# A change to a kernel

A Trainium2 kernel in Tile. Each change is traced through the code before it is run; then its result is given, and at the end why.

## The inputs

From the reference program:

~~~python
D_MODEL = 2048
BATCH = 1
SEQ = 512
DEPTH = 1
BRANCH_WIDTH = 1024
N_BRANCH = 3
A_HEADS = 8
A_KV_HEADS = 2
A_HEAD_DIM = 128
A_WIDTH = A_HEADS * A_HEAD_DIM
IDX_HEADS = 16
IDX_DIM = 64
TOPK_MAX = 256
IDX_SCALE = (IDX_DIM ** -0.5) * (IDX_HEADS ** -0.5)
A_SCALE = A_HEAD_DIM ** -0.5
B_HEADS = 8
B_Q_RANK = 512
B_KV_RANK = 256
B_NOPE = 128
B_ROPE = 64
B_QK_DIM = B_NOPE + B_ROPE
B_V = 128
B_WIDTH = B_HEADS * B_V
B_SCALE = B_QK_DIM ** -0.5
ROPE_THETA = 10000.0
N_MEM = 256
C_HEADS = 4
C_HEAD_DIM = 256
C_WIDTH = C_HEADS * C_HEAD_DIM
C_SCALE = C_HEAD_DIM ** -0.5
REL_BUCKETS = 32
REL_MAX_DIST = 128
Q_BLOCK = 128
EPS = 1e-6
IN_SIZES = (
    A_WIDTH,
    A_KV_HEADS * A_HEAD_DIM,
    A_KV_HEADS * A_HEAD_DIM,
    A_WIDTH,
    IDX_HEADS * IDX_DIM,
    IDX_DIM,
    IDX_HEADS,
    B_Q_RANK,
    B_KV_RANK,
    B_ROPE,
    B_WIDTH,
    C_WIDTH,
    C_WIDTH,
    N_BRANCH * D_MODEL,
)
IN_WIDTH = int(sum(IN_SIZES))
_drawn_inputs = setup_inputs
def setup_inputs(seed: int = 0) -> dict:
    key = jax.random.key(seed)
    ks = jax.random.split(key, 24)
    f32 = jnp.float32
    def nrm(k, shape, fan_in):
        return jax.random.normal(k, shape, f32) * (fan_in ** -0.5)
    def gain(k, shape):
        return 1.0 + 0.02 * jax.random.normal(k, shape, f32)
    x = jax.random.normal(ks[0], (BATCH, SEQ, D_MODEL), f32)
    mem = jax.random.normal(ks[1], (BATCH, N_MEM, D_MODEL), f32)
    positions = jnp.broadcast_to(jnp.arange(SEQ, dtype=jnp.int32)[None, :], (BATCH, SEQ))
    rel_bias = 0.5 * jax.random.normal(ks[2], (REL_BUCKETS, A_HEADS), f32)
    return {
        "x": x,
        "mem": mem,
        "positions": positions,
        "rel_bias": rel_bias,
        "norm_g": gain(ks[3], (DEPTH, D_MODEL)),
        "mem_norm_g": gain(ks[4], (DEPTH, D_MODEL)),
        "w_in": nrm(ks[5], (DEPTH, D_MODEL, IN_WIDTH), D_MODEL),
        "a_q_norm_g": gain(ks[6], (DEPTH, A_HEAD_DIM)),
        "a_k_norm_g": gain(ks[7], (DEPTH, A_HEAD_DIM)),
        "b_q_lat_norm_g": gain(ks[8], (DEPTH, B_Q_RANK)),
        "b_kv_lat_norm_g": gain(ks[9], (DEPTH, B_KV_RANK)),
        "w_b_uq": nrm(ks[10], (DEPTH, B_Q_RANK, B_HEADS * B_QK_DIM), B_Q_RANK),
        "w_b_ukv": nrm(ks[11], (DEPTH, B_KV_RANK, B_HEADS * (B_NOPE + B_V)), B_KV_RANK),
        "b_q_norm_g": gain(ks[12], (DEPTH, B_QK_DIM)),
        "b_k_norm_g": gain(ks[13], (DEPTH, B_QK_DIM)),
        "w_mem_kv": nrm(ks[14], (DEPTH, D_MODEL, 2 * C_WIDTH), D_MODEL),
        "c_q_norm_g": gain(ks[15], (DEPTH, C_HEAD_DIM)),
        "c_k_norm_g": gain(ks[16], (DEPTH, C_HEAD_DIM)),
        "w_branch": nrm(ks[17], (DEPTH, N_BRANCH, BRANCH_WIDTH, D_MODEL), BRANCH_WIDTH),
        "w_out": nrm(ks[18], (DEPTH, D_MODEL, D_MODEL), D_MODEL),
    }
def setup_inputs(seed=0):
    import zlib
    import numpy as np
    out = dict(_drawn_inputs(seed))
    spreads = {}
    factors = {'norm_g': 8.0,
     'mem_norm_g': 8.0,
     'a_q_norm_g': 8.0,
     'a_k_norm_g': 8.0,
     'b_q_lat_norm_g': 8.0,
     'b_kv_lat_norm_g': 8.0,
     'b_q_norm_g': 8.0,
     'b_k_norm_g': 8.0,
     'c_q_norm_g': 8.0,
     'c_k_norm_g': 8.0}
    for name, (base, spread) in spreads.items():
        noise = np.random.default_rng([zlib.crc32(name.encode()), seed]).standard_normal(out[name].shape)
        drawn = base * np.exp(spread * noise) if base else spread * noise
        out[name] = __import__('jax').numpy.asarray(drawn.astype(out[name].dtype))
    for name, factor in factors.items():
        out[name] = (out[name] * factor).astype(out[name].dtype)
    return out
~~~

## The kernel

This version passes the check below. Parts that the changes do not touch are left out, as marked.

~~~python
import math
from contextlib import ExitStack, contextmanager
import numpy as np
import concourse.bass as bass
import concourse.tile as tile
from concourse import mybir
from concourse._compat import with_exitstack
F32 = mybir.dt.float32
F32R = mybir.dt.float32r
BF = mybir.dt.bfloat16
I32 = mybir.dt.int32
AF = mybir.ActivationFunctionType
# ... lines 13 to 16 left out
P = 128
# ... lines 18 to 20 left out
KT = D // P
# ... lines 22 to 60 left out
        self.wrote, self.read = {}, {}
# ... lines 62 to 74 left out
        src = 1
# ... lines 76 to 147 left out
        self.plan.read[t.tensor.name] = {"slot": self.free(tag, bufs)}
# ... lines 149 to 203 left out
class Kern:
    LOOK = 3
# ... lines 206 to 226 left out
    def split(self, hi, lo, src, gain=None):
        nc = self.nc
        if gain is None:
            nc.scalar.activation(hi, src, AF.Copy)
            nc.vector.tensor_tensor(lo, src, hi, op=OP.subtract)
        else:
            nc.scalar.activation(hi, src, AF.Copy, scale=gain)
            nc.vector.scalar_tensor_tensor(lo, src, gain, hi, op0=OP.mult, op1=OP.subtract)
    def split_in_turn(self, hi, lo, src, gain=None):
        nc = self.nc
        if gain is None:
            nc.scalar.activation(hi, src, AF.Copy)
            yield [hi]
            nc.vector.tensor_tensor(lo, src, hi, op=OP.subtract)
        else:
            nc.scalar.activation(hi, src, AF.Copy, scale=gain)
            yield [hi]
            nc.vector.scalar_tensor_tensor(lo, src, gain, hi, op0=OP.mult, op1=OP.subtract)
# ... lines 245 to 257 left out
    def strassen_jobs(self, ci, c):
# ... lines 259 to 263 left out
        if isinstance(w, dict):
            order = [("P1", kb) for kb in range(nkb)]
            for ps in (("P2",), ("P5", "P6", "P7"), ("P4", "P3")):
                order += [(p, kb) for kb in range(nkb) for p in ps]
            return [dict(c=c, kb=kb, p=p, sh=sh, first=kb == 0 and p in ("P1", "P5", "P6", "P7"),
                         last=kb == nkb - 1, raws=[w[p](kb)], cols=512) for p, kb in order]
# ... lines 270 to 282 left out
    def stream(self):
        nc = self.nc
        mm = nc.tensor.matmul
        tt = nc.vector.tensor_tensor
        jobs = []
        for ci, c in enumerate(self.chunks):
            jobs += self.jobs_of(ci, c)
        for jb in jobs:
# ... lines 291 to 293 left out
        for ji, jb in enumerate(jobs):
            jb["lids"] = []
            for r in jb["raws"]:
# ... lines 297 to 299 left out
                elif "kp" in jb["c"]:
                    tag = "wraw" if nstr % 6 < 3 else "sraw"
                    nstr += 1
                elif jb["c"].get("early"):
                    tag = "wraw" if ji % 7 < 3 else "mraw"
# ... lines 305 to 312 left out
        st = dict(nload=0, nprep=0, lo=[])
# ... lines 314 to 331 left out
                    nc.sync.dma_start(r, l["src"]())
                raw[st["nload"]] = r
                st["nload"] += 1
                most -= 1
        def done(*ids):
            for i in ids:
                loads[i]["done"] = True
                raw.pop(i)
            load_some(99)
        def new_pair():
            return [self.wp.tile([P, 2, 512], F32R, name=n, tag=n, bufs=4) for n in ("whi", "wlo")]
        def flush():
            while st["lo"]:
                st["lo"].pop(0)["f"]()
        def tick():
            for x in st["lo"]:
                x["wait"] -= 1
            if st["lo"] and st["lo"][0]["wait"] <= 0:
                flush()
        self.tick = tick
        def halves(jb, src, w, ids=(), now=False):
            h, l = new_pair()
            h, l = h[:, :, :w], l[:, :, :w]
            nc.scalar.activation(h, src, AF.Copy)
            flush()
            jb["hl"] = (h, l)
            def low():
                tt(l, src, h, op=OP.subtract)
                done(*ids)
            st["lo"].append(dict(f=low, wait=1 if "kp" in jb["c"] else 2, job=st["nprep"]))
            if now:
                flush()
        def prep(jb):
            c, w = jb["c"], jb["cols"]
            if "kp" not in c or jb["ready"]:
                i, = jb["lids"]
                halves(jb, raw[i][:, :, :w], w, [i])
                return
            g, sh, p, kb = jb["g"], jb["sh"], jb["p"], jb["kb"]
            if p == "P1":
                g["ids"] = jb["lids"]
                g["11"], g["12"], g["22"] = [raw[i][:, :, :w] for i in jb["lids"]]
                halves(jb, g["11"], w, now=True)
                tt(g["11"], g["12"], g["11"], op=OP.subtract)
            elif p == "P5":
                if kb == 0:
                    sh["T2"] = self.gp.tile([P, c["kp"], 512], F32, name="T2", tag="t2")
                tt(sh["T2"][:, 2 * kb:2 * kb + 2, :w], g["22"], g["11"], op=OP.subtract)
                halves(jb, g["11"], w, g["ids"][:1])
            elif p == "P6":
                tt(g["12"], g["22"], g["12"], op=OP.subtract)
                done(g["ids"][2])
                halves(jb, sh["T2"][:, 2 * kb:2 * kb + 2, :w], w)
                self.flags.add("P6 made")
            elif p == "P7":
                halves(jb, g["12"], w, g["ids"][1:2])
            elif p == "P2":
                g["ids"] = jb["lids"]
                g["21"], g["22"] = [raw[i][:, :, :w] for i in jb["lids"]]
                t2 = sh["T2"][:, 2 * kb:2 * kb + 2, :w]
                tt(t2, g["21"], t2, op=OP.subtract)
                halves(jb, g["21"], w, g["ids"][:1])
            elif p == "P4":
                halves(jb, sh["T2"][:, 2 * kb:2 * kb + 2, :w], w)
            else:
                halves(jb, g["22"], w, g["ids"][1:2])
        def prep_upto(n):
            while st["nprep"] < min(n, len(jobs)):
                jb = jobs[st["nprep"]]
                if "kp" in jb["c"] and not jb["ready"] and not {"hops", "%s made" % jb["p"]} & self.flags:
                    return
                load_some(99)
                prep(jb)
                st["nprep"] += 1
        for f in self.first_loads:
            f()
            load_some(1)
        yield "boot"
        def wait(need):
            return any(n and n not in self.flags for n in (need if isinstance(need, tuple) else (need,)))
# ... lines 412 to 420 stand in the diff
            need = c["need"]
            if callable(need):
                need = need(jb["p"], jb["kb"]) if strassen else need(jb["k"])
            while wait(need) or jb["first"] and wait(c.get("start")):
                yield "stall"
            if st["lo"] and st["lo"][0]["job"] <= ji:
                flush()
            wh, wl = jb["hl"]
            if strassen:
                sets, kb, p = jb["sh"], jb["kb"], jb["p"]
                if jb["first"]:
                    if c.get("pre") and p == "P1":
                        c["pre"]()
                    ring = (self.pg, self.pn)[(self.turn + (p in ("P6", "P7"))) % 2]
                    sets[p] = [ring.bank([P, 512]) for _ in range(2)]
                    if p == "P7":
                        self.turn += 1
                banks = sets[dict(P2="P1", P4="P7", P3="P5").get(p, p)]
                fresh = p in ("P1", "P6", "P7", "P5")
                op = c["ops"][p]
                for t in range(2):
                    for kk in range(2):
                        k = 2 * kb + kk
                        for x, (a, b) in enumerate(((0, wh), (0, wl), (1, wh))):
                            mm(banks[t][:, :jb["cols"]], op(a, k, t), b[:, kk], start=fresh and k == 0 and x == 0,
                               stop=jb["last"] and kk == 1 and x == 2, skip_group_check=True)
                        if jb["ready"] and kk == 0:
                            yield
                    if jb["last"]:
                        c["sinks"](p, t, sets)
                    if t == 0:
                        yield
                jb.pop("hl")
                if ji + 1 < len(jobs) and jobs[ji + 1].get("c") is not c:
                    self.flags.add("strassen %d" % self.chunks.index(c))
                yield
                continue
            if jb["first"]:
                if c.get("pre"):
                    c["pre"]()
                ring = c.get("ring") or self.pg
                ring = ring() if callable(ring) else ring
                c["ps"] = [ring.bank([P, 512]) for _ in range(c["nb"])]
            acts = [c["act"](jb["k"] + kk) for kk in range(2)]
            self.backlog = self.CLEAR if jb["last"] and "gates" in self.flags else self.BACKLOG
            order = [(kk, b) for kk in range(2) for b in range(c["nb"])]
            if jb["first"] or jb["last"]:
                order.sort(key=lambda x: x[1])
            if ji == 0:
                for x, (a, w) in enumerate(((0, wh), (1, wh), (0, wl))):
                    for kk, b in order:
                        mm(c["ps"][b], acts[kk][a][:, b * P:(b + 1) * P], w[:, kk], start=kk == x == 0, stop=False)
                        yield
                jb.pop("hl")
                continue
            for kk, b in order:
                k = jb["k"] + kk
                ah, al = acts[kk]
                s, e = k == 0, k == c["nk"] - 1
                p = c["ps"][b]
                if c["mode"] == "tm":
                    n = c["cols"]
                    sl = slice(b * P, (b + 1) * P)
                    mm(p[:, :n], ah[:, sl], wh[:, kk, :n], start=s, stop=False)
                    mm(p[:, :n], ah[:, sl], wl[:, kk, :n], start=False, stop=False)
                    mm(p[:, :n], al[:, sl], wh[:, kk, :n], start=False, stop=e)
                else:
                    m = min(P, c["cols"] - b * P)
                    sl = slice(b * P, b * P + m)
                    mm(p[:m], wh[:, kk, sl], ah, start=s, stop=False)
                    mm(p[:m], wh[:, kk, sl], al, start=False, stop=False)
                    mm(p[:m], wl[:, kk, sl], ah, start=False, stop=e)
                if e:
                    c["evac"](b, p)
                if (kk, b) == order[-1]:
                    jb.pop("hl")
                    if c.get("post") and e:
                        c["post"]()
                yield
    SLACK = (500.0, 300.0)
    SLACK_PE = (2000.0, 900.0)
    GAP = 3
    BOOT = 3
    WARM = (28, 24)
    REST = 4
    BACKLOG = 4500.0
    CLEAR = 1500.0
    backlog = BACKLOG
    def defer(self, f, last, gap=1):
        self.kept += [f] + [lambda: None] * (gap - 1)
        if last:
            self.later, self.kept = self.later + self.kept, []
    def run(self, main, threads):
        live = [dict(gen=g, wait=()) for g in threads]
        def when(th):
            w = th["wait"]
            if isinstance(w, str):
                return 0.0 if w in self.flags else None
            late = "gates" in self.flags
            return self.plan.ready(w or (), self.SLACK[late], self.SLACK_PE[late])
        def step(th):
            try:
                th["wait"] = next(th["gen"])
            except StopIteration:
                live.remove(th)
        def sweep():
            for th in list(live):
                for _ in range(4):
                    c = self.plan.clock
                    t = when(th)
                    if t is None or t > c["pe"] or max(c["dve"], c["act"]) > c["pe"] + self.backlog:
                        break
                    step(th)
                    if th not in live or th["wait"] is None:
                        break
        def force():
            c = [(when(th), i) for i, th in enumerate(live) if when(th) not in (None, math.inf)]
            if self.later:
                self.later.pop(0)()
                return
            assert c, "deadlock %s %s" % (sorted(self.flags), [(th["gen"].__name__, th["wait"]) for th in live])
            t, i = min(c)
            self.plan.clock["pe"] = max(self.plan.clock["pe"], t)
            step(live[i])
        for r in main:
            if r == "boot":
                for _ in range(self.BOOT):
                    step(live[0])
            elif r == "stall":
                force()
            else:
                self.tick()
                if self.later:
                    self.later.pop(0)()
                sweep()
        while live:
            force()
    def setup(self):
        nc, A = self.nc, self.A
        cp = self.cp
        jp = self.wp.tile([P, 2, 512], I32, name="jp", tag="ev", bufs=4)[:, 0, :P]
        nc.gpsimd.iota(jp, pattern=[[1, P]], base=0, channel_multiplier=-1)
        self.ident = cp.tile([P, P], F32, name="ident")
        cp.tile([P, 24], F32, name="rest")
        warm = cp.tile([P, 1], F32, name="warm")
        nc.vector.memset(warm, 0.0)
        nc.scalar.activation(warm, warm, AF.Copy)
        nc.vector.tensor_scalar(self.ident, jp, 0.0, None, op0=OP.is_equal)
        self.identb = cp.tile([P, P], BF, name="identb")
        nc.vector.tensor_scalar(self.identb, jp, 0.0, None, op0=OP.is_equal)
        self.idle(self.WARM[0])
        self.mneg = cp.tile([P, P], F32, name="mneg")
        nc.vector.tensor_scalar(self.mneg, jp, 0.0, NEG, op0=OP.is_gt, op1=OP.mult)
        self.mlow = cp.tile([P, P], F32, name="mlow")
        nc.vector.tensor_scalar(self.mlow, jp, 0.0, LOW, op0=OP.is_gt, op1=OP.mult)
        self.mnegb = cp.tile([P, P], BF, name="mnegb")
        nc.vector.tensor_copy(self.mnegb, self.mneg)
    def idle(self, n):
        bank = self.pas[1].bank([P, 512])
        for _ in range(n):
            self.nc.tensor.matmul(bank[:, :P], self.identb, self.identb, start=True, stop=True)
    def small_loads(self):
        nc, A, cp = self.nc, self.A, self.cp
        self.cst = cp.tile([P, 33], F32, name="cst")
        nc.gpsimd.dma_start(self.cst, A["consts"])
        def col(name, src, n):
            t = cp.tile([P, n], F32, name=name)
            nc.gpsimd.dma_start(t, src.rearrange("o (n p) -> p (o n)", p=P),)
            return t
        self.g_x = col("g_x", A["norm_g"], KT)
        self.g_aq = col("g_aq", A["a_q_norm_g"], 1)
        self.g_ak = col("g_ak", A["a_k_norm_g"], 1)
        self.g_bl = col("g_bl", A["b_q_lat_norm_g"], 4)
        self.g_bk = col("g_bk", A["b_kv_lat_norm_g"], 2)
        self.g_bqn = col("g_bqn", A["b_q_norm_g"][:, :P], 1)
        self.g_bkn = col("g_bkn", A["b_k_norm_g"][:, :P], 1)
        self.g_cq = col("g_cq", A["c_q_norm_g"], 2)
        self.g_ck = col("g_ck", A["c_k_norm_g"], 2)
        self.g_bqr = cp.tile([P, 64], F32, name="g_bqr")
        nc.gpsimd.dma_start(self.g_bqr, A["b_q_norm_g"][:, P:].to_broadcast([P, 64]))
        self.g_bkr = cp.tile([P, 64], F32, name="g_bkr")
        nc.gpsimd.dma_start(self.g_bkr, A["b_k_norm_g"][:, P:].to_broadcast([P, 64]))
    def rotary_tables(self, pool):
        nc, A, cp = self.nc, self.A, self.cp
        pos = A["positions"]
        pi = pool.tile([P, NT], I32, name="pos_i")
        nc.gpsimd.dma_start(pi, pos.rearrange("o (n p) -> p (o n)", p=P))
        pf = pool.tile([P, NT], F32, name="pos_f")
        nc.vector.tensor_copy(pf, pi)
        n = NT * 32
        ang = pool.tile([P, NT, 32], F32, name="ang")
        nc.vector.tensor_tensor(ang, bc(pf, [P, NT, 32], 2), bc(self.cst[:, 1:33], [P, NT, 32], 1),
                                op=OP.mult)
        k = pool.tile([P, NT, 32], F32, name="rk")
        kh = pool.tile([P, NT, 32], F32, name="rkh")
        kl = pool.tile([P, NT, 32], F32, name="rkl")
        M = 12582912.0
        nc.vector.tensor_scalar(k, ang, 1.0 / (2 * math.pi), M, op0=OP.mult, op1=OP.add)
        nc.vector.tensor_scalar(k, k, M, None, op0=OP.subtract)
        nc.vector.tensor_scalar(kh, k, M * 4096.0, M * 4096.0, op0=OP.add, op1=OP.subtract)
        nc.vector.tensor_tensor(kl, k, kh, op=OP.subtract)
        two_pi = 2 * math.pi
        c1 = float(np.float32(round(two_pi * 2 ** 9) / 2 ** 9))
        c2 = float(np.float32(round((two_pi - c1) * 2 ** 21) / 2 ** 21))
        c3 = float(np.float32(two_pi - c1 - c2))
        r = ang
        for c in (c1, c2, c3):
            for kk in (kh, kl):
                nc.vector.scalar_tensor_tensor(r, kk, -c, r, op0=OP.mult, op1=OP.add)
        pi_f = float(np.nextafter(np.float32(math.pi), np.float32(0)))
        nc.vector.tensor_scalar(r, r, pi_f, -pi_f, op0=OP.min, op1=OP.max)
        self.sin = cp.tile([P, NT, 32], F32, name="sin")
        self.cos = cp.tile([P, NT, 32], F32, name="cos")
        nc.scalar.activation(self.sin, r, AF.Sin)
        nc.vector.tensor_scalar(k, r, -1.0, None, op0=OP.mult)
        nc.vector.tensor_tensor(k, r, k, op=OP.max)
        nc.vector.tensor_scalar(k, k, -1.0, math.pi / 2, op0=OP.mult, op1=OP.add)
        nc.scalar.activation(self.cos, k, AF.Sin)
    def sum_squares(self, pool, xs, dst):
        nc = self.nc
        junk = pool.tile([P, 1024], BF, name="junk", tag="junk")
        parts = pool.tile([P, 4], F32, name="parts", tag="parts", bufs=2)
        for i, x in enumerate(xs):
            nc.scalar.activation(junk[:, :x.shape[1]], x, AF.Square, accum_out=parts[:, i:i + 1])
            yield
            yield
        nc.vector.tensor_reduce(dst, parts[:, :len(xs)], axis=AX.X, op=OP.add)
    def turn_tokens(self, n, src, half, gain, name, boot=False):
        nc = self.nc
        per = 4 // n
        prev = None
        def finish():
            k0, pt = prev
            ks = range(k0, k0 + per)
            ps = [pt[:, k - k0].rearrange("p a b -> p (a b)") for k in ks]
            for k, x in zip(ks, ps):
                nc.scalar.activation(half(k)[0], x, AF.Copy, scale=gain[:, k:k + 1])
            for k, x in zip(ks, ps):
                nc.vector.scalar_tensor_tensor(half(k)[1], x, gain[:, k:k + 1], half(k)[0], op0=OP.mult,
                                               op1=OP.subtract)
                self.flags.add("%s%d" % (name, k))
# ... lines 662 to 669 stand in the diff
                nc.tensor.transpose(pt[:, k - k0, t], x, self.ident)
            if prev:
# ... lines 672 to 685 stand in the diff
        yield from self.turn_tokens(2, lambda t, k: (xs[k // 4][:, t, k % 4 * P:(k % 4 + 1) * P], xs[k // 4]),
                                    lambda k: (hi[:, k], lo[:, k]), self.g_m, "mem", True)
        self.flags.add("mem")
        ss = pool.tile([P, 2], F32, name="m_ss")
        v = pool.tile([P, 2], F32, name="m_v")
        for t in range(2):
            yield from self.sum_squares(pool, [x[:, t] for x in xs], ss[:, t:t + 1])
        yield
        nc.vector.tensor_scalar(v, ss, 1.0 / D, EPS, op0=OP.mult, op1=OP.add)
        self.rsqrt(pool, self.mem_rs, v, 2)
    def x_thread(self, pool):
        nc = self.nc
        src = self.A["x"][0]
        yield "mem"
        xs = []
        ss = pool.tile([P, NT], F32, name="x_ss")
        rs = pool.tile([P, NT], F32, name="x_rs")
        v = pool.tile([P, NT], F32, name="x_v")
        for t in range(NT):
            xs.append([])
            for q in range(2):
                x = pool.tile([P, 1024], F32, name="px", tag="px", bufs=8)
                nc.sync.dma_start(x, src[t * P:(t + 1) * P, q * 1024:(q + 1) * 1024])
                xs[t].append(x)
                for _ in range(self.REST):
                    yield
        self.small_loads()
        for t in range(NT):
            yield xs[t]
            yield from self.sum_squares(pool, xs[t], ss[:, t:t + 1])
        yield [ss]
        nc.vector.tensor_scalar(v, ss, 1.0 / D, EPS, op0=OP.mult, op1=OP.add)
        self.rsqrt(pool, rs, v, NT)
        for t in range(NT):
            for x in xs[t]:
                nc.vector.tensor_scalar(x, x, rs[:, t:t + 1], None, op0=OP.mult)
                yield
        yield from self.turn_tokens(NT, lambda t, k: (xs[t][k // 8][:, k % 8 * P:(k % 8 + 1) * P], xs[t][k // 8]),
                                    self.act_h, self.g_x, "x")
        self.flags.add("x")
        self.rotary_tables(pool)
        yield "iq0 begun"
        self.open_gates()
    def spill_tile(self, key, nb, cols):
        t = self.dp.tile([P, nb, cols], F32, name="sp_" + key)
        self.sp[key] = t
        return t
    def stage(self):
        return self.wp.tile([P, 2, 512], F32, name="stage", tag="ev", bufs=4)
    def to_dram(self, key, nb, cols, scale=None, sums=()):
        nc = self.nc
        dt = self.spill_tile(key, nb, cols)
        box = {}
        def evac(b, p):
            if b % 2 == 0:
                box["st"] = self.stage()
            st = box["st"]
            src, dst = p[:, :cols], st[:, b % 2, :cols]
            sc = 1.0 if scale is None else scale()[:, b:b + 1]
            if b % 2 == 0:
                nc.scalar.activation(dst, src, AF.Copy, scale=sc)
            else:
                if scale is None:
                    nc.vector.tensor_copy(dst, src)
                else:
                    nc.vector.tensor_scalar(dst, src, sc, None, op0=OP.mult)
                nc.gpsimd.dma_start(dt[:, b - 1:b + 1], st[:, :, :cols])
            if b == nb - 1:
                self.flags.add(key)
            def squares():
                for c0, c1, d in sums:
                    junk = self.wp.tile([P, 512], BF, name="junk", tag="junk")
                    nc.scalar.activation(junk[:, :c1 - c0], st[:, b % 2, c0:c1], AF.Square, accum_out=d(b))
                if b == nb - 1:
                    self.flags.add(key + " sums")
            if sums:
                self.defer(squares, b == nb - 1)
        return evac
    def silu_to_dram(self, key):
        nc = self.nc
        dt = self.spill_tile(key, 4, 512)
        box = {}
        def evac(b, p):
            if b % 2 == 0:
                box["st"] = self.stage()
# ... lines 771 to 776 left out
    def latent_thread(self):
        nc = self.nc
        yield "gates"
        for i, (key, n, gain, (hi, lo)) in enumerate((("bcq", 512, self.g_bl, self.cqT),
# ... lines 781 to 785 left out
            for half in range(n // 256):
                raw = self.lp.tile([P, NT, 256], F32, name="lraw", tag="lraw")
                nc.gpsimd.dma_start(raw, self.sp[key][:, :, half * 256:half * 256 + 256])
                if half == 0:
# ... lines 790 to 794 left out
                for k in range(2 * half, 2 * half + 2):
# ... lines 796 to 800 left out
                    self.split(hi[:, k], lo[:, k], pt, gain[:, k:k + 1])
# ... lines 802 to 819 left out
        tt(x, src, bc(g, [P, NT, 64], 1), op=OP.mult)
# ... lines 821 to 826 left out
    def softmax(self, pool, blocks, scale, tag, act, bank):
# ... lines 828 to 830 left out
        for i, (_, ps) in enumerate(blocks):
            nc.vector.tensor_reduce(st[:, 0, i:i + 1], ps, axis=AX.X, op=OP.max, negate=True)
        nc.vector.tensor_tensor(st[:, 1], st[:, 0], scale, op=OP.mult)
        yield [st]
        for i, (pr, ps) in enumerate(blocks):
            nc.scalar.activation(pr, ps, AF.Exp, bias=st[:, 1, i:i + 1], scale=scale[:, i:i + 1],
# ... lines 837 to 840 left out
        for i, (pr, _) in enumerate(blocks):
# ... lines 842 to 1051 left out
    def b_part(self, x):
# ... lines 1053 to 1056 left out
        for h in range(8):
# ... lines 1058 to 1066 left out
            for t in tiles:
# ... lines 1068 to 1070 left out
                for i, (a, b) in enumerate(((qh, kh), (qh, kl), (ql, kh), (qs, rh), (qs, rl))):
# ... lines 1072 to 1082 left out
            if x == 0:
                halves = [til([P, 3, P], F32R, "p" + y) for y in "hl"]
# ... lines 1085 to 1087 left out
            elif x == 1:
                if h:
                    yield "B2 %d" % (h - 1)
                self.b_pair = [til([P, NT, 2, P], F32R, "p" + y) for y in "hl"]
# ... lines 1092 to 1095 left out
                continue
# ... lines 1097 to 1107 left out
            for b in range(m):
                i0 = 0 if b < m - 1 else 1
                if x:
                    hl = [y[:, b, i0:] for y in halves]
                else:
                    hl = [y[:, 2 * b:2 + b] for y in halves]
                for i, (v, y) in enumerate(((vh, hl[0]), (vh, hl[1]), (vl, hl[0]))):
# ... lines 1115 to 1123 left out
    def idx_thread(self, apre, kpool):
        nc = self.nc
        yield "gates"
        with self.slots("ipool") as pool:
# ... lines 1128 to 1154 left out
            def finish(pd, t, hs):
                S = (t + 1) * P
                n = len(hs)
                r = pool.tile([P, 512], F32, name="i_r", tag="i_r")
                nc.scalar.activation(r[:, :n * S], pd[:, :n * S], AF.Relu)
                self.pm.release(pd)
                yield [r]
                for i, h in enumerate(hs):
                    x = r[:, i * S:(i + 1) * S]
                    if h == 0:
                        nc.vector.tensor_scalar(sc[t], x, iw[:, t, 0:1], None, op0=OP.mult)
                    else:
                        nc.vector.scalar_tensor_tensor(sc[t], x, iw[:, t, h:h + 1], sc[t], op0=OP.mult, op1=OP.add)
            for hp in range(8):
# ... lines 1169 to 1188 left out
                for t, hs in ((1, (0, 1)), (2, (0,)), (2, (1,)), (3, (0,)), (3, (1,))):
# ... lines 1190 to 1192 left out
                    for i, a in enumerate(hs):
# ... lines 1194 to 1197 left out
                    yield from finish(pd, t, [2 * hp + a for a in hs])
# ... lines 1199 to 1237 left out
    def a_prepare(self):
# ... lines 1239 to 1290 left out
        for g in range(2):
            kk = akv[:, :, g * P:(g + 1) * P]
            nc.vector.tensor_tensor(kk, kk, bc(rs[:, :, 8 + g], [P, NT, P], 2), op=OP.mult)
# ... lines 1294 to 1304 left out
    def a_bias(self, t, bm):
# ... lines 1306 to 1313 left out
        def add(pb, b, jq):
            js = slice(jq * 8, jq * 8 + 8)
            bs = slice(b * P, (b + 1) * P)
            m = self.mask[t][:, bs].rearrange("p (s g) -> p s g", s=4)[:, :, js]
            m = bc(m, [P, 4, 4, 8], 1)
            dst = [bm[g][:, :, bs].rearrange("p h (s g) -> p h s g", s=4)[:, :, :, js] for g in range(2)]
            part = [[pb[:, :, i, 4 * g:4 * g + 4].rearrange("p g h s -> p h s g") for i in range(2)]
                    for g in range(2)]
            for g in range(2):
                nc.vector.tensor_tensor(dst[g], part[g][0], m, op=OP.add)
            for g in range(2):
                nc.vector.tensor_tensor(dst[g], part[g][1], dst[g], op=OP.add)
            self.pm.release(pb)
# ... lines 1327 to 1332 left out
        for x, (b, jq) in enumerate(steps):
            st = ahead.pop(0)
# ... lines 1335 to 1346 left out
    def a_heads(self, t, g, j):
# ... lines 1348 to 1364 left out
        pt = ring.bank([P, 2, P])
# ... lines 1366 to 1377 left out
        for i in range(2):
            yield [qh, ql, ring]
            pg = ring.bank([P, 512])
            for n, (x, y) in enumerate(((qh, kh), (qh, kl), (ql, kh))):
# ... lines 1382 to 1409 left out
        for b in range(t + 1):
            for n, (x, y) in enumerate(((vh, ph), (vh, pl), (vl, ph))):
# ... lines 1412 to 1447 left out
    def h_ops_thread(self):
# ... lines 1449 to 1456 left out
        for g in range(2):
# ... lines 1458 to 1460 left out
            for x, (j, i) in enumerate(blocks):
                hi, lo = [y[:, :, 256 * i:256 * i + 256] for y in self.h[2 * j + g]]
                tt(r[:, x], hi, lo, op=OP.add)
# ... lines 1464 to 1489 left out
    def strassen_chunk(self, w, to, final=None, done=None, tail=False, n=512):
# ... lines 1491 to 1500 left out
        def sinks(p, t, sets):
# ... lines 1502 to 1505 left out
            elif p == "P6":
# ... lines 1507 to 1509 left out
            elif p == "P7":
# ... lines 1511 to 1519 left out
            elif p == "P2":
# ... lines 1521 to 1531 left out
            elif p == "P4":
# ... lines 1533 to 1536 left out
            elif p == "P3":
# ... lines 1538 to 1591 left out
    def t_thread(self):
        nc = self.nc
        self.w_sums = {}
        first = min(i for i, x in enumerate(self.chunks) if "kp" in x)
        for c in range(2):
# ... lines 1597 to 1606 left out
            for x, adds in enumerate(([("T1", b[0, 1]), ("T3", b[1, 1])],
# ... lines 1608 to 1616 left out
    def u_place(self, k, name):
        return self.hp[0].tile([P, 4, T], F32R, name=name, tag="h%s%d" % ("hl"[k % 2], k // 2))
    def u_tile(self, k):
        return self.u_place(k, "u").rearrange("p (x k) t -> p x k t", x=2)
    def u_thread(self):
        nc = self.nc
        self.u = {}
        for n in (2, 1, 0):
# ... lines 1625 to 1627 left out
            if n == 2:
                yield "z half"
# ... lines 1630 to 1665 left out
    def branch_chunk(self, i, n, c):
# ... lines 1667 to 1691 left out
                def add():
                    nc.vector.tensor_tensor(m, box["m"][b // 2][:, b % 2], g, op=OP.add)
# ... lines 1694 to 1701 left out
        def post():
# ... lines 1703 to 1714 left out
            def halves(d):
                pt = box[d]
                nc.scalar.activation(taken(d)[1], pt.rearrange("p (t x) -> p t x", t=NT), AF.Copy, scale=0.5)
                hi, lo = self.m_op(pair, "A2" if odd else "A1")
                src = pt if odd else pt[:, :256]
                nc.scalar.activation(hi[:, d], src, AF.Copy, scale=0.5)
                nc.vector.scalar_tensor_tensor(lo[:, d], src, 0.5, hi[:, d], op0=OP.mult, op1=OP.subtract)
# ... lines 1722 to 1724 left out
            def sums(d):
# ... lines 1726 to 1732 left out
                for n, x in (("E", e), ("O", o)):
                    hi, lo = [y[:, d].rearrange("p (t x) -> p t x", t=NT) for y in self.m_op(pair, n)]
                    self.split(hi, lo, x)
# ... lines 1736 to 1747 left out
            for x, s in enumerate(steps):
# ... lines 1749 to 1757 left out
    def out_chunk(self, c):
# ... lines 1759 to 1770 left out
        def sinks(p, t, sets):
# ... lines 1772 to 1776 left out
            elif p == "P6":
# ... lines 1778 to 1781 left out
            elif p == "P7":
# ... lines 1783 to 1795 left out
            elif p == "P4":
                tt(at(1, 0), sets["P7"][t], at(1, 0), op=OP.add)
                put(1, 0, t)
            elif p == "P3":
# ... lines 1800 to 1826 left out
    def build(self):
        ctx, tc, A = self.ctx, self.tc, self.A
        self.flags, self.sp, self.chunks, self.later, self.kept = set(), {}, [], [], []
# ... lines 1830 to 1886 left out
        self.h = [[self.hp[q // 2].tile([P, 4, T], F32R, name="h%s%d" % (x, q)) for x in "hl"] for q in range(4)]
# ... lines 1888 to 1900 left out
        for c in range(4):
# ... lines 1902 to 1904 left out
            self.chunk(wm[:, c * 512:(c + 1) * 512], KT, 512, lambda k: (memh[:, k], meml[:, k]), "tm", 2,
                       self.to_dram(key, 2, 512, lambda: self.mem_rs, sums), lambda k: "mem%d" % (k + 1))
            self.chunks[-1]["early"] = True
        def z_chunk(n, c):
            col = (AZ, BZ, CZ)[n] + c * 512
            act = self.act_h
            if n == 1 and c == 1:
                act = lambda k: (k == 8 and self.flags.add("z half"), self.act_h(k))[1]
# ... lines 1913 to 1957 left out
        for i, n in enumerate((2, 1, 0)):
# ... lines 1959 to 1963 left out
        self.g_m = self.cp.tile([P, KT], F32, name="g_m")
        g_rows = self.cp.tile([KT, P], F32, name="g_rows")
        self.mem_in = [sp.tile([P, 2, 512], F32, name="px", tag="px", bufs=8) for _ in range(4)]
        src = A["mem"][0].rearrange("(t p) d -> p t d", p=P)
# ... lines 1968 to 1974 left out
        def gains():
            pt = self.pb.bank([P, KT])
            self.nc.tensor.transpose(pt, g_rows, self.ident[:KT, :KT])
            self.nc.scalar.activation(self.g_m, pt, AF.Copy)
# ... lines 1979 to 1988 left out
_INS = ["x", "mem", "positions", "rel_bias", "norm_g", "mem_norm_g", "w_in", "a_q_norm_g", "a_k_norm_g",
# ... lines 1990 to 2004 left out
~~~

## The check

Each version is built for the chip and then run in the instruction-level simulator with its race detector on. The run must end, and the outputs must be finite and agree with the reference within bounds. A version can fail by a data race, a semaphore race, a deadlock, NaN or inf, wrong values, a read of memory that it has not written, or a refusal by the build. The simulator fills memory that was never written with NaN and refuses most reads of bytes that still belong to an earlier tile. Tile gives a tile its slot at its first write; tiles of one tag take their slots in the order in which the code first writes them, while other ready work may be reordered; a deadlock over slots is found when the kernel is built. The race detector takes semaphore waits and drains, with what follows from them, as order. Queue order serves between TensorE's matmuls and transposes, except in the row-tile case below; on another engine it does not order a compute instruction's write after an earlier compute instruction's read, whatever the distance. It also counts as data races, when nothing orders them, two engines on one PSUM bank and 32-partition quadrant, reads included; two matmuls from different row tiles of one tiling mode into one bank and quadrant; and two Pool instructions in which different Q7 cores both read or both write the same 16 partitions, the cores being counted from each operand's start partition. A wait on an engine's compute instruction covers its earlier compute instructions. Most reads of SBUF or PSUM bytes last written under another tensor's name are refused, padding included.

## Change 1, to the kernel above

~~~diff
--- before.py
+++ after.py
@@ -412,9 +412,9 @@
         for ji, jb in enumerate(jobs):
             c = jb["c"]
             strassen = "kp" in c
-            prep_upto(ji + 1 + min(self.LOOK, max(ji - 1, 0)))
-            if ji:
-                self.flags.add("second block")
+            prep_upto(ji + 1 + (min(ji, 1) if ji < 7 else self.LOOK))
+            if ji < 8:
+                self.flags.add("job %d" % ji)
             while st["nprep"] <= ji:
                 yield "stall"
                 prep_upto(ji + 1)
@@ -662,8 +662,8 @@
         for i, k0 in enumerate(range(0, KT, per)):
             ring = (self.pa, self.pb)[i % 2]
             blocks = [(k, t) + src(t, k) for k in range(k0, k0 + per) for t in range(n)]
-            if boot and i == 2:
-                yield "second block"
+            if boot and i > 1:
+                yield "job %d" % (i - 1)
             yield [x[3] for x in blocks] + [ring]
             pt = ring.bank([P, per, n, P])
             for k, t, x, _ in blocks:
@@ -672,14 +672,15 @@
                 yield [prev[1]]
                 finish()
             prev = (k0, pt)
-            if boot and i < 2:
+            if boot:
                 if i == 0:
                     self.idle(self.WARM[1])
                 yield [pt]
                 finish()
                 prev = None
-        yield [prev[1]]
-        finish()
+        if prev:
+            yield [prev[1]]
+            finish()
     def mem_thread(self, pool, hi, lo):
         nc = self.nc
         xs = self.mem_in
~~~

### Trace

1. Diff by hunk.
 - `stream`: look-ahead becomes `min(ji, 1) if ji < 7 else self.LOOK`. This touches `whi`/`wlo` (4 slots each) and the raw weight tags. Flag `second block` is replaced by flags `job 0` to `job 7`.
 - `turn_tokens`, the wait: with `boot`, blocks `i > 1` wait on `job i-1`. The banks are those of `self.pa` and `self.pb`.
 - `turn_tokens`, the body: with `boot`, every block finishes at once and `prev` goes back to None. The tail is guarded by `if prev:`.

2. Look-ahead. `prep_upto` targets before: ji=0 gives 1, 1 gives 2, 2 gives 4, 3 gives 6, 4 gives 8. After: 0 gives 1, 1 gives 3, 2 gives 4, 6 gives 8, 7 gives 11. Can more than four pairs be needed? At ji=7, jobs 7, 8, 9 and 10 hold pairs, which is four, and pair 10 takes the slot of job 6, whose matmuls are already issued. No excess.

3. Is `wl` written before its matmul? `halves` calls `flush()` before it appends a new `low`, so at most one stays pending. At ji=1, prep of job 2 flushes the low part of job 1. At ji=0, `st["lo"][0]["job"] <= ji` holds with 0 <= 0 and flushes. At ji=7 only job 10 is pending. Each `wl` is written before its matmul.

4. Raw loads. Early jobs use `wraw` for `ji % 7 < 3`, else `mraw`. At ji=1 job 2 is prepared, whose load is the third of `wraw`. Job 10 reuses the class of job 3, whose `done` ran long before. The gate inside `load_some` is left out; the printed order gives no cycle.

5. Can the new flags deadlock? For memory tokens `n=2`, `per=2`, `KT=16`, so blocks i=0..7 have k0=0,2,...,14. The memory chunk has `need` equal to `"mem%d" % (k + 1)`; job ji has k=2*ji and needs `mem(2*ji+1)`, set by block ji. Block 2 waits on `job 1`, set on entering job 1. Block 7 waits on `job 6`. When job 7 stalls for `mem15`, `job 6` is already set and `force` can step the thread. The flags close in order. Whether a left-out line still waits on `second block` cannot be told.

6. `prev` and banks. With `boot`, `prev = (k0, pt)`, `yield [pt]`, `finish()`, `prev = None`; `if prev:` is false in the next block and after the loop. Without `boot`, the last block is still finished by the guarded tail. Each bank is read before the thread moves on, so fewer banks are alive than before. The transposes go to the bank first and the reads follow under Tile's own waits. Nothing opens here.

7. What follows the last block in `mem_thread`? It sets `mem`, runs `sum_squares` for t=0 and t=1, does a bare `yield`, then `tensor_scalar(v, ss, ...)` and `self.rsqrt(pool, self.mem_rs, v, 2)`. This is the write of `mem_rs`. Who reads it? The chunk's evacuation, `to_dram(key, 2, 512, lambda: self.mem_rs, sums)`, evaluates `scale()[:, b:b + 1]` and issues `nc.scalar.activation(dst, src, AF.Copy, scale=sc)`. No flag in `need` names `mem_rs`; its order rests on how far the thread has come in the trace.

8. Count of steps. `sum_squares` over four tiles yields twice per tile, so 8 per t and 16 in all, plus the bare `yield`: 17 yields of None. In `sweep`, `th["wait"] is None` breaks after one step, so each costs one ordinary yield of the stream. `force` steps without such a yield, but while the stream runs only when it stalls.

9. Supply after the change. Block 7 cannot start before `job 6` is set, at the start of job 6. The chunk has nb=2, so `order` has four entries, one yield each: job 6 gives 4. Job 7 is the last with k=14,15, sorted by b to (0,0), (1,0), (0,1), (1,1). The first evacuation is at (1,0), where k=15 makes `e` true, before that entry's yield. So at most 4+1=5 sweeps lie between the start of block 7 and the first read of `mem_rs`, against 17 bare yields.

10. Could a stall supply the rest? In job 7 the loop `while wait(need)` ends once `mem15` is in the flags, which `finish` sets before the sums begin. Memory jobs need no preparation flag, so the `nprep` loop does not stall. No printed `start` belongs to this chunk. The stalls end before `rsqrt`.

11. Check against the passing code. There the blocks from i=2 were free once job 1 was entered. Jobs 1 to 6 give 24 yields and job 7 one more, 25 in all; 17 bare yields leave about 8 for blocks 2 to 7, which take up to four timed steps per sweep. That is feasible there, and the new flags remove exactly that lead.

12. Consequence. The ScalarE evacuation of job 7 for b=0 is traced with `self.mem_rs[:, 0:1]` as scale while nothing has written `mem_rs`. Tile orders a read after writes traced earlier; a write traced later can only become a write after that read. The tile has no written bytes at that point.

13. Weighing. Flags, pairs, banks and the `prev` guard close. The remaining fault is the read of `mem_rs` ahead of `rsqrt`, and it does not depend on timing, since even the most favourable sweep count is 5. Left-out chunk construction could reorder the first jobs, which is the remaining doubt. The forecast is a read of memory that was never written, met at the first memory chunk's evacuation.

Verdict before the run: it reads memory that it has not written, or goes out of bounds (chance of passing: 17 in 100).

### Result

The version read memory that it had not written, or went out of bounds.

~~~text
RuntimeError: Attempt to read data for sbuf tensor mem_rs_135 (id: 13) accessed memory that's uninitialized
~~~

## Trying a fix

Steps 7 to 12 found this fault: `mem_rs_135` (id: 13) is the `self.mem_rs` that the job 7 evacuation passes as scale before `self.rsqrt` is traced. The repair chosen here makes the last job of each memory chunk wait for that write; its `need` is the place, because stalls step the thread.

~~~diff
--- before.py
+++ after.py
@@ -695,4 +695,5 @@
         nc.vector.tensor_scalar(v, ss, 1.0 / D, EPS, op0=OP.mult, op1=OP.add)
         self.rsqrt(pool, self.mem_rs, v, 2)
+        self.flags.add("mem rs")
     def x_thread(self, pool):
         nc = self.nc
@@ -1905,5 +1906,6 @@
                     for j in range(2 if c < 2 else 0)]
             self.chunk(wm[:, c * 512:(c + 1) * 512], KT, 512, lambda k: (memh[:, k], meml[:, k]), "tm", 2,
-                       self.to_dram(key, 2, 512, lambda: self.mem_rs, sums), lambda k: "mem%d" % (k + 1))
+                       self.to_dram(key, 2, 512, lambda: self.mem_rs, sums),
+                       lambda k: "mem%d" % (k + 1) if k < KT - 2 else "mem rs")
             self.chunks[-1]["early"] = True
         def z_chunk(n, c):
~~~

Job 7 has k=14, so it now stalls until `mem rs` is set, after `rsqrt` and after block 7 has set `mem15`. The evacuations then follow the write in the trace. Block 7 waits only for `job 6`, and the 17 bare yields need no later job, so `force` can finish the thread. The remaining risks are that the stall steps `x_thread` too, which shares the `px` slots, and the left-out planning code. Chance of passing: 85 in 100.

The patched version passed the check.

The run confirms that `mem_rs` is written before its readers and that the new stall deadlocks nothing; the patched version was not run on a chip. The patch cures the fault and keeps the whole change. All matmuls of job 7 are traced after the write, though only its evacuations read the scale. Moving the `sum_squares` loop and `rsqrt` ahead of `turn_tokens` would also put the write first in the trace; that version was not run.

## Why change 1 failed

The deciding rule comes from the code and Tile's dependency tracking: a write traced later cannot feed an earlier read. Before the change only lead protected the evacuation: blocks 2 to 7 opened at job 1, which left 25 yields of the stream, and no flag guarded the scale.

A chip would be harmed too (not run): in the first memory chunk ScalarE would scale block b=0 by leftover SBUF bytes, with no error. VectorE would do the same to block b=1, which is traced only two sweeps later.

The trace in hindsight. The forecast was right. Step 9 decided it, with step 8's count, and step 10 closed the stall route. Steps 7, 8, 9, 10 and 12 hold. Steps 4, 5, 10 and 13 leaned on left-out lines (loading, other waits on `second block`, any `start`, chunk order). The first message names the tile but not the chunk that read it. The program reached the simulator, which settles the doubt about a slot deadlock at build for that version. The patched version passed with every hunk of the change in place, so the check found no second fault behind the first.

To carry over. When a change gates or delays a generator that shares its thread with a later producer, count the yields left between the gate and the first consumer against those that the producer still needs, and check whether any flag names the produced tile.
